# A change to a kernel

A Trainium2 kernel in raw Bass. Each change is traced through the code before it is run; then its result is given, and at the end why.

## The inputs

From the reference program:

~~~python
D_MODEL = 1024
BATCH = 1
SEQ = 2048
DEPTH = 1
N_META = 16
EXPAND = 2
D_MIX = EXPAND * D_MODEL
POOL_WINDOWS = (2, 4, 8, 16)
N_POOL_GROUPS = len(POOL_WINDOWS)
D_POOL = D_MIX // 4
POOL_GROUP = D_POOL // N_POOL_GROUPS
MAX_WINDOW = max(POOL_WINDOWS)
D_SSM = D_MIX - D_POOL
SSM_HEAD_DIM = 64
N_SSM_HEADS = D_SSM // SSM_HEAD_DIM
N_SSM_GROUPS = 4
HEADS_PER_GROUP = N_SSM_HEADS // N_SSM_GROUPS
D_STATE = 128
CONV_WIDTH = 4
CHUNK = 128
D_XBC = D_SSM + 2 * N_SSM_GROUPS * D_STATE
D_IN_PROJ = D_POOL + D_SSM + D_XBC + N_SSM_HEADS
META_PAD = (-N_META) % CHUNK
D_FF = 4 * D_MODEL
EPS = 1e-5
kernel_name = "hymba_pool_ssd_hybrid"
_drawn_inputs = setup_inputs
def setup_inputs(seed: int = 0) -> dict:
    key = jax.random.key(seed)
    ks = jax.random.split(key, 20)
    f32 = jnp.float32
    nrm = lambda k, shape, s: jax.random.normal(k, shape, f32) * s
    dt0 = jnp.exp(jax.random.uniform(ks[8], (DEPTH, N_SSM_HEADS), f32, np.log(1e-3), np.log(1e-1)))
    return {
        "x": nrm(ks[0], (BATCH, SEQ, D_MODEL), 1.0),
        "meta": nrm(ks[1], (N_META, D_MODEL), 1.0),
        "norm_mix_w": 1.0 + nrm(ks[2], (DEPTH, D_MODEL), 0.05),
        "w_in": nrm(ks[3], (DEPTH, D_MODEL, D_IN_PROJ), D_MODEL ** -0.5),
        "pool_w": nrm(ks[4], (DEPTH, N_POOL_GROUPS, POOL_GROUP, POOL_GROUP), POOL_GROUP ** -0.5),
        "pool_scale": 1.0 + nrm(ks[5], (DEPTH, D_POOL), 0.1),
        "conv_w": nrm(ks[6], (DEPTH, CONV_WIDTH, D_XBC), CONV_WIDTH ** -0.5),
        "conv_b": nrm(ks[7], (DEPTH, D_XBC), 0.02),
        "dt_bias": dt0 + jnp.log(-jnp.expm1(-dt0)),
        "a_log": jnp.log(jax.random.uniform(ks[9], (DEPTH, N_SSM_HEADS), f32, 1.0, 16.0)),
        "d_skip": 1.0 + nrm(ks[10], (DEPTH, N_SSM_HEADS), 0.1),
        "ssm_norm_w": 1.0 + nrm(ks[11], (DEPTH, D_SSM), 0.05),
        "w_out": nrm(ks[12], (DEPTH, D_MIX, D_MODEL), D_MIX ** -0.5),
        "norm_ffn_w": 1.0 + nrm(ks[13], (DEPTH, D_MODEL), 0.05),
        "w_ff1": nrm(ks[14], (DEPTH, D_MODEL, D_FF), D_MODEL ** -0.5),
        "w_ff2": nrm(ks[15], (DEPTH, D_FF, D_MODEL), D_FF ** -0.5),
        "norm_f_w": 1.0 + nrm(ks[16], (D_MODEL,), 0.05),
    }
def setup_inputs(seed=0):
    import zlib
    import numpy as np
    out = dict(_drawn_inputs(seed))
    spreads = {}
    factors = {'meta': 2.752, 'conv_b': 2.846}
    for name, (base, spread) in spreads.items():
        noise = np.random.default_rng([zlib.crc32(name.encode()), seed]).standard_normal(out[name].shape)
        drawn = base * np.exp(spread * noise) if base else spread * noise
        out[name] = __import__('jax').numpy.asarray(drawn.astype(out[name].dtype))
    for name, factor in factors.items():
        out[name] = (out[name] * factor).astype(out[name].dtype)
    return out
~~~

## The kernel

This version passes the check below. Parts that the changes do not touch are left out, as marked.

~~~python
from contextlib import ExitStack
import concourse.bass as bass
from concourse import mybir
P = 128
D_MODEL, SEQ, N_META = 1024, 2048, 16
D_POOL, D_SSM, HEAD = 512, 1536, 64
GROUPS, HEADS_PER_GROUP = 4, 6
HEADS = GROUPS * HEADS_PER_GROUP
GW = HEADS_PER_GROUP * HEAD
D_FF = 4096
EPS = 1e-5
FAR = -1e30
COL_Z, COL_X = D_POOL, D_POOL + D_SSM
COL_B = COL_X + D_SSM
COL_C = COL_B + GROUPS * P
COL_DT = COL_C + GROUPS * P
TB = 512
BLOCKS = SEQ // TB
CH = TB // P
KT = D_MODEL // P
CONV_TILES = (D_SSM + 2 * GROUPS * P) // P
STEPS = GROUPS * CH
UNITS_G = 8
U_POOL = GROUPS * UNITS_G
U_OUT = U_POOL + D_POOL // P
U_FF = U_OUT + 16
UNITS = U_FF + 64
RING = 4
QUADS = UNITS // RING
UPS = U_OUT + 32
OUT_ORDER = (2, 3, 4, 5, 0, 1, 6, 7)
H_TILES_AFTER = (1, 2, 3, 4)
NEXT_TILES = ((0, 1), (2,), (3,), (4,), (5,), (6,), (7,), ())
F32 = mybir.dt.float32
F32R = mybir.dt.float32r
ALU = mybir.AluOpType
ACT = mybir.ActivationFunctionType
F_PAR = 5 * TB + 16
F_Z = 2 * F_PAR - 16
F_SIZE = F_Z + 3 * TB
F_NORM_W, F_JUNK = CH * D_MODEL, CH * D_MODEL + 1024
POOL_STEPS = 2 + STEPS + STEPS
DVE_STEPS = 114
class Signal:
    def __init__(self, sem, per_block, start=1):
        self.sem, self.per_block, self.start = sem, per_block, start
    def wait(self, eng, b, n):
        assert self.start + n >= 1
        eng.wait_ge(self.sem, b * self.per_block + (self.start + n))
class Steps:
    def __init__(self, eng, sem):
        self.eng, self.sem, self.base, self.n = eng, sem, 0, 0
    def link(self, ins):
        self.n += 1
        ins.then_inc(self.sem, 1)
        self.eng.wait_ge(self.sem, self.base + self.n)
def conv_tile(n):
    g, j = divmod(n, UNITS_G)
    if n >= U_POOL or j >= 5:
        return None
    return [12 + g, 16 + g, 3 * g, 3 * g + 1, 3 * g + 2][j]
def unit_column(n):
    g, j = divmod(n, UNITS_G)
    if n >= U_POOL:
        return (n - U_POOL) * P
    if j >= 5:
        return COL_Z + g * GW + (j - 5) * P
    return COL_X + conv_tile(n) * P
def build(nc, x, meta, norm_mix_w, w_in, pool_w, pool_scale, conv_w, conv_b, dt_bias, a_log,
          d_skip, ssm_norm_w, w_out, norm_ffn_w, w_ff1, w_ff2, norm_f_w, out):
    ctx = ExitStack()
    with ctx:
        def sb(name, shape, dt=F32):
            return ctx.enter_context(nc.sbuf_tensor(name, shape, dt))
        def sem(name):
            return ctx.enter_context(nc.semaphore(name))
        signals = []
        def sig(name, per_block, start=1):
            signals.append(Signal(sem(name), per_block, start))
            return signals[-1]
# ... lines 81 to 89 left out
        F = sb("F", [P, F_SIZE])
        pre = sb("pre", [P, 2, TB + 16])
        win_tmp = sb("win_tmp", [P, TB + 16])
        acc = sb("acc", [P, 2, TB + 16])
        E = nc.alloc_sbuf_tensor_at("E", [P, HEADS_PER_GROUP, P], F32, offset=T_lo_at)
# ... lines 95 to 97 left out
        zs = sb("zs", [P, GW])
# ... lines 99 to 101 left out
        S = sb("S", [P, GROUPS, GW])
        hist = sb("hist", [P, CONV_TILES, 3])
# ... lines 104 to 119 left out
        NB = CH * HEADS
# ... lines 121 to 133 left out
        ssy, rsy = small[:, 32:33], small[:, 36:37]
        bank = [ctx.enter_context(nc.psum_tensor(f"bank{i}", [P, 512], F32)) for i in range(4)]
        decay_ps = ctx.enter_context(nc.psum_tensor("bank45", [P, 2, 512], F32))
        bank += [decay_ps[:, 0, :], decay_ps[:, 1, :]]
        bank += [ctx.enter_context(nc.psum_tensor(f"bank{i}", [P, 512], F32)) for i in (6, 7)]
        W_CONV, W_BIAS, W_NMIX, W_NFFN, W_PSC, W_NSSM = 0, 80, 100, 108, 116, 120
        def group_tile(g, j):
            if j >= 5:
                return F[:, F_Z + (j - 5) * TB:F_Z + (j - 4) * TB]
            o = (g % 2) * F_PAR + j * TB
            return F[:, o:o + TB]
        def per_head(t, c, g, rows=P):
            o = c * HEADS + g * HEADS_PER_GROUP
            return t[0:rows, o:o + HEADS_PER_GROUP].unsqueeze(2).to_broadcast(
                [rows, HEADS_PER_GROUP, HEAD])
        def by_head(t):
            return t.rearrange("p (r d) -> p r d", d=HEAD)
        raw_ready = [sig(f"raw_ready{i}", 16 * QUADS, 0) for i in range(RING)]
        w_hi_ready = sig("w_hi_ready", UNITS, 0)
        w_lo_ready = sig("w_lo_ready", UNITS, 0)
        unit_done = sig("unit_done", UNITS, 0)
        up_evac = sig("up_evac", UPS, 2)
        up_out = sig("up_out", UPS, 2)
        tap_ready = sig("tap_ready", CONV_TILES)
        th_ready = sig("th_ready", CONV_TILES)
        hn_ps = sig("hn_ps", 2 * KT)
        hn_hi = sig("hn_hi", 2 * KT)
        hn_lo = sig("hn_lo", 2 * KT, 2)
        h_loaded = sig("h_loaded", 16)
        next_loaded = sig("next_loaded", 16)
# ... lines 164 to 180 left out
        seg_s_ready = sig("seg_s_ready", GROUPS)
        xb_ps = sig("xb_ps", STEPS)
        ab_ps = sig("ab_ps", STEPS)
        zc_ps = sig("zc_ps", STEPS)
        xb_ready = sig("xb_ready", STEPS)
        exp_ready = sig("exp_ready", STEPS)
        zs_ready = sem("zs_ready")
        xw_ready = sig("xw_ready", STEPS)
        g_ready = sig("g_ready", STEPS)
        yoff_ps = sig("yoff_ps", STEPS)
        yo_ready = sig("yo_ready", STEPS)
        ty_ready = sig("ty_ready", STEPS)
        ydiag_ps = sig("ydiag_ps", STEPS)
        state_ps = sig("state_ps", STEPS)
        gated = sig("gated", STEPS)
        state_ready = sig("state_ready", STEPS)
        scd_ready = sig("scd_ready", STEPS)
        ssy_ready = sig("ssy_ready", STEPS)
        rsy_ready = sig("rsy_ready", STEPS)
        yn_ready = sig("yn_ready", STEPS)
        yT_ps = sig("yT_ps", STEPS)
        yT_hi = sig("yT_hi", STEPS)
# ... lines 203 to 207 left out
        down_add = sig("down_add", 24, 4)
        wf_loaded = sig("wf_loaded", 16)
        out_ready = sig("out_ready", CH)
        stored = sig("stored", 64)
        ff_hi = sig("ff_hi", 32, 0)
        ff_sq = sig("ff_sq", 32, 0)
        hist_step = sem("hist_step")
        dve_sem, pool_sem = sem("dve_step"), sem("pool_step")
        rows_loaded, consts = sem("rows_loaded"), sem("consts")
        c_pool, c_vec, c_act, c_pe = sem("c_pool"), sem("c_vec"), sem("c_act"), sem("c_pe")
        meta_raw = [sem(f"meta_raw{i}") for i in range(RING)]
        meta_used = sem("meta_used")
        m_x = sem("m_x")
# ... lines 221 to 229 left out
        TILES = 16
# ... lines 231 to 240 left out
        def m_bank(m):
            return bank[(4, 5, 6, 7, 0, 1)[m // 4]]
        def m_stage(j):
            o = (0, 512, 1024, 1536, 2880, 3392)[j]
            return F[0:16, o:o + 512]
        def softplus_first(dve, src, rows, n, bias):
            steps = dve
            steps.link(nc.vector.tensor_tensor(v[0:rows, 0:n], src, bias, ALU.add))
            return nc.vector.scalar_tensor_tensor(nv[0:rows, 0:n], v[0:rows, 0:n], -1.0,
                                                  v[0:rows, 0:n], ALU.mult, ALU.min)
        def softplus_rest(steps, rows, n, chunks):
            R, N = slice(0, rows), slice(0, n)
            steps.link(nc.vector.tensor_scalar(q_[R, N], ev[R, N], 2.0, None, ALU.add))
            steps.link(nc.vector.reciprocal(s_[R, N], q_[R, N]))
            steps.link(nc.vector.tensor_tensor(s_[R, N], s_[R, N], ev[R, N], ALU.mult))
            steps.link(nc.vector.tensor_tensor(q_[R, N], s_[R, N], s_[R, N], ALU.mult))
            steps.link(nc.vector.tensor_scalar(nv[R, N], q_[R, N], 1.0 / 17, None, ALU.mult))
            for k in (15, 13, 11, 9, 7, 5, 3):
                steps.link(nc.vector.scalar_tensor_tensor(nv[R, N], nv[R, N], 1.0 / k, q_[R, N],
                                                          ALU.add, ALU.mult))
            steps.link(nc.vector.scalar_tensor_tensor(nv[R, N], nv[R, N], 1.0, s_[R, N],
                                                      ALU.add, ALU.mult))
            steps.link(nc.vector.tensor_scalar(v[R, N], v[R, N], 0.0, None, ALU.max))
            steps.link(nc.vector.scalar_tensor_tensor(dtt[R, N], nv[R, N], 2.0, v[R, N],
                                                      ALU.mult, ALU.add))
            three = "p (c h) -> p c h"
            return nc.vector.scalar_tensor_tensor(
                dA[R, N].rearrange(three, h=HEADS), dtt[R, N].rearrange(three, h=HEADS), -1.0,
                expa[R, :].unsqueeze(1).to_broadcast([rows, chunks, HEADS]), ALU.mult, ALU.mult)
        def put(sp, n, src):
            sp.dma_start(raw[:, n % RING, :].rearrange("p (k c) -> p k c", c=src.shape[2]),
                         src).then_inc(raw_ready[n % RING].sem, 16)
        def in_unit(n):
            c = unit_column(n)
            return win[:, c:c + P].rearrange("(k p) c -> p k c", p=P)
        def high_part(act, quads, n):
            act.wait_ge(raw_ready[n % RING].sem, 16 * quads + 16 * (n // RING + 1))
            if not (isinstance(quads, int) and n < 2):
                act.wait_ge(unit_done.sem, RING * quads + (n - 1))
            nc.scalar.activation(w_hi[:, n % 2, :], raw[:, n % RING, :], ACT.Copy
                                 ).then_inc(w_hi_ready.sem, 1)
        def low_part(pool, quads, n):
            pool.wait_ge(w_hi_ready.sem, RING * quads + (n + 1))
            nc.gpsimd.tensor_tensor(w_lo[:, n % 2, :], raw[:, n % RING, :],
                                    w_hi[:, n % 2, :].bitcast(F32), ALU.subtract
                                    ).then_inc(w_lo_ready.sem, 1)
# ... lines 287 to 298 left out
                def meta_unit(m):
                    col = COL_X + m * P if m < CONV_TILES else (m - CONV_TILES) * P
                    sp.dma_start(raw[:, m % RING, :].rearrange("p (k c) -> p k c", c=P),
                                 win[:, col:col + P].rearrange("(k p) c -> p k c", p=P)
                                 ).then_inc(meta_raw[m % RING], 16)
# ... lines 304 to 404 left out
                def to_features(j):
                    pe.wait_ge(m_staged, j + 1)
                    dst = m_feat if j < 4 else m_rest
                    for i in range(4):
                        mm = nc.tensor.transpose(dst[:, (4 * j + i) % TILES, :],
                                                 m_stage(j)[:, i * P:(i + 1) * P],
                                                 ident[0:16, 0:16])
                    return mm
# ... lines 413 to 494 left out
                def stage(j):
                    dve.wait_ge(meta_used, 4 * j + 4)
                    nc.vector.tensor_copy(m_stage(j), m_bank(4 * j)[0:16, :]
                                          ).then_inc(m_staged, 1)
# ... lines 499 to 560 left out
        def mixer_plan():
            for g in range(1, GROUPS + 1):
                for c in range(CH):
                    n = g * UNITS_G + 2 * c
                    n1, n2 = (n, n + 1) if g < GROUPS else (None, U_POOL + c)
                    yield (g - 1) * CH + c, g - 1, c, n1, n2
        with nc.Block() as block:
            @block.sync
            def _(sp):
                def load(quads, n, src):
                    sp.wait_ge(w_lo_ready.sem, RING * quads + (n - RING + 1))
                    put(sp, n, src)
# ... lines 573 to 611 left out
            def _(pool):
                def inverse_root(b, dst, src, sums, nsum, count, n_out):
                    sums.wait(pool, b, nsum)
                    steps.link(nc.gpsimd.tensor_tensor(src, src, eps[:, 0:n_out], ALU.add))
                    nc.gpsimd.tensor_tensor(dst, src, neg_half[:, 0:n_out], ALU.pow
                                            ).then_inc(count.sem, 1)
                steps = Steps(pool, pool_sem)
                with pool.Fori(0, BLOCKS) as b:
# ... lines 620 to 623 left out
                    for q, g, c, n1, n2 in mixer_plan():
# ... lines 625 to 628 left out
                        xb_ready.wait(pool, b, q + 1)
                        gated.wait(pool, b, q)
                        steps.link(nc.gpsimd.tensor_tensor(by_head(ty[:, :]), by_head(xb[:, 0:GW]),
                                                           per_head(dsk, 0, g), ALU.mult))
# ... lines 633 to 659 left out
            def _(act):
                def evac(b, n):
                    s = n % 2
                    ps = bank[s][:, :]
                    up_out.wait(act, b, n - 1)
                    unit_done.wait(act, b, n + 1)
                    ct = conv_tile(n)
                    if ct is not None:
                        w3 = par[:, W_CONV + 60 + ct:W_CONV + 61 + ct]
                        nc.scalar.activation(acc[:, s, 0:TB], ps, ACT.Identity, scale=w3,
                                             bias=par[:, W_BIAS + ct:W_BIAS + ct + 1])
                        nc.scalar.activation(pre[:, s, 3:3 + TB], ps, ACT.Copy
                                             ).then_inc(up_evac.sem, 1)
                    elif n < U_POOL:
                        nc.scalar.activation(pre[:, s, 0:TB], ps, ACT.Tanh, scale=0.5)
                        nc.scalar.activation(acc[:, s, 0:TB], ps, ACT.Copy, scale=0.5
                                             ).then_inc(up_evac.sem, 1)
                    else:
                        nc.scalar.activation(pre[:, s, 16:16 + TB], ps, ACT.Copy
                                             ).then_inc(up_evac.sem, 1)
                def tanh(b, n):
                    if n is None or conv_tile(n) is None:
                        return
                    k = sum(conv_tile(m) is not None for m in range(n + 1))
                    tap_ready.wait(act, b, k)
                    nc.scalar.activation(pre[:, n % 2, 0:TB], acc[:, n % 2, 0:TB], ACT.Tanh
                                         ).then_inc(th_ready.sem, 1)
                def norm_tile(b, i, weight):
                    k = i % KT
                    hn_ps.wait(act, b, i + 1)
                    nc.scalar.activation(hnT_hi[:, k, :], bank[2 + k % 2][:, :], ACT.Copy,
                                         scale=par[:, weight + k:weight + k + 1]
                                         ).then_inc(hn_hi.sem, 1)
                def y_high(b, q):
                    g, c = divmod(q, CH)
                    yT_ps.wait(act, b, q + 1)
                    for i in range(3):
                        w = par[:, W_NSSM + 3 * g + i:W_NSSM + 3 * g + i + 1]
                        last = nc.scalar.activation(T_hi[:, 4 + 3 * g + i, c * P:(c + 1) * P],
                                                    bank[2][:, i * P:(i + 1) * P], ACT.Copy,
                                                    scale=w)
                    last.then_inc(yT_hi.sem, 1)
                def y_squares(b, q):
                    gated.wait(act, b, q + 1)
                    rsy_ready.wait(act, b, q)
                    yn_ready.wait(act, b, q)
                    nc.scalar.activation(yo[:, :], y[:, :], ACT.Square, scale=GW ** -0.5,
                                         accum_out=ssy[:, :]
                                         ).then_inc(ssy_ready.sem, 1)
                def negated_sums(b, g):
                    nc.scalar.activation(seg_s[0:56, g % 2, :],
                                         ones[0:56, :].unsqueeze(1).to_broadcast([56, CH, P]),
                                         ACT.Copy, scale=in_group[:, g:g + 1])
                    acsT_lo_ready.wait(act, b, 1)
                    nc.scalar.activation(seg_s[64:120, g % 2, :], acsT[:, :].bitcast(F32), ACT.Copy,
                                         scale=not_group[:, g:g + 1]
                                         ).then_inc(seg_s_ready.sem, 1)
                def sums(b, src, dst, i):
                    sumsq.wait(act, b, i)
                    nc.scalar.activation(squares[:, 0:src.shape[1]], src, ACT.Square,
                                         scale=D_MODEL ** -0.5, accum_out=dst
                                         ).then_inc(sumsq.sem, 1)
                with act.Fori(0, BLOCKS) as b:
# ... lines 723 to 741 left out
                    for q, g, c, n1, n2 in mixer_plan():
                        if q == 0:
                            acsT_ps.wait(act, b, 1)
                            nc.scalar.activation(acsT[0:HEADS, :], bank[3][0:HEADS, :], ACT.Copy
                                                 ).then_inc(acsT_hi_ready.sem, 1)
                            negated_sums(b, 0)
                        if n1 is not None:
                            high_part(act, quads, n1 + 2)
                            evac(b, n1)
# ... lines 751 to 753 left out
                        nc.scalar.activation(
                            E[:, :, :].rearrange("p (j r) l -> p j (r l)", j=2),
                            decay_ps[:, :, 0:GW], ACT.Exp).then_inc(exp_ready.sem, 1)
                        if c == 0 and g + 1 < GROUPS:
                            negated_sums(b, g + 1)
                        xb_ps.wait(act, b, q + 1)
                        state_ps.wait(act, b, q)
                        ty_ready.wait(act, b, q)
                        xw_ready.wait(act, b, q)
                        nc.scalar.activation(xb[:, :], bank[2][:, :], ACT.Copy
                                             ).then_inc(xb_ready.sem, 1)
                        if q:
                            y_squares(b, q - 1)
                        tanh(b, n1)
                        high_part(act, quads, n2 + 2)
                        evac(b, n2)
                        if q:
                            y_high(b, q - 1)
                        pending = n2
                    y_squares(b, STEPS - 1)
                    for d in range(2):
                        for u in range(8):
                            high_part(act, quads, U_OUT + d * 8 + u + 2)
                            if d == 0 and u < 2:
                                for i in (2 * u, 2 * u + 1):
                                    mix_ps.wait(act, b, i + 1)
                                    nc.scalar.activation(T_hi[:, i, :], bank[2 + i % 2][:, :],
                                                         ACT.Copy,
                                                         scale=par[:, W_PSC + i:W_PSC + i + 1]
                                                         ).then_inc(mix_hi.sem, 1)
                            if d == 0 and u == 2:
                                y_high(b, STEPS - 1)
                            if d == 1 and u in H_TILES_AFTER:
                                norm_tile(b, H_TILES_AFTER.index(u), W_NFFN)
                            if d == 1 and u >= CH:
                                t = u - CH
                                if t == 0:
# ... lines 791 to 797 left out
                    for hf in range(2):
                        with act.Fori(0, 4) as i:
                            for r in range(RING):
# ... lines 801 to 809 left out
                                nc.scalar.activation(
                                    T_hi[:, bass.ds(i * RING + r, 1), :].rearrange(
                                        "p a t -> p (a t)"),
                                    pre[:, r % 2, 0:TB], ACT.Square).then_inc(ff_hi.sem, 1)
                        for d in range(2):
                            for kp in range(8):
# ... lines 816 to 835 left out
            def _(pe):
                def up_unit(s, k0=0, k1=KT):
                    k3 = "p (k c) -> p k c"
                    whi = w_hi[:, s, :].rearrange(k3, c=P)
                    wlo = w_lo[:, s, :].rearrange(k3, c=P)
                    for k in range(k0, k1):
                        for j, (w, t) in enumerate(((whi, hnT_hi), (whi, hnT_lo), (wlo, hnT_hi))):
                            mm = nc.tensor.matmul(bank[s][:, :], w[:, k, :], t[:, k, :],
                                                  start=(k == 0 and j == 0),
                                                  stop=(k == KT - 1 and j == 2))
                    if k1 == KT:
                        mm.then_inc(unit_done.sem, 1)
                def unit(b, n, k0=0, k1=KT):
                    w_lo_ready.wait(pe, b, n + 1)
                    up_evac.wait(pe, b, n - 1)
                    up_unit(n % 2, k0, k1)
# ... lines 852 to 869 left out
                def norm_transposes(b, i, src):
                    k = i % KT
                    hn_lo.wait(pe, b, i - 1)
                    for t in range(CH):
                        mm = nc.tensor.transpose(bank[2 + k % 2][:, t * P:(t + 1) * P],
                                                 src[:, t, k * P:(k + 1) * P], ident[:, :])
                    mm.then_inc(hn_ps.sem, 1)
                def slot1(b, q, g, c):
# ... lines 878 to 882 left out
                    if c == 0:
                        seg_s_ready.wait(pe, b, g + 1)
                    exp_ready.wait(pe, b, q)
                    for j in range(2):
                        nc.tensor.matmul(
                            bank[4 + j][:, 0:GW].rearrange("p (r l) -> p r l", l=P),
                            ident_r[:, :], barred[:, :].unsqueeze(1).to_broadcast([P, 3, P]),
                            start=True, stop=False)
                    for j in range(2):
                        mm = nc.tensor.matmul(
                            bank[4 + j][:, 0:GW].rearrange("p (r l) -> p r l", l=P),
                            seg_s[:, g % 2, cols], seg_l[:, c, 3 * j:3 * j + 3, :],
                            start=False, stop=True)
# ... lines 896 to 900 left out
                        yT_lo.wait(pe, b, q - 1)
                    for i, j in enumerate((2, 3, 4, 0)):
                        mm = nc.tensor.transpose(bank[2][:, i * P:(i + 1) * P],
                                                 group_tile(g, j)[:, cols], ident[:, :])
                    mm.then_inc(xb_ps.sem, 1)
                    g_ready.wait(pe, b, q)
                    if c == 0:
                        up_out.wait(pe, b, (g + 1) * UNITS_G)
                    for i in range(3):
                        nc.tensor.transpose(bank[3][:, i * P:(i + 1) * P],
                                            group_tile(g, 5 + i)[:, cols], ident[:, :])
                    nc.tensor.matmul(bank[3][:, GW:GW + P], group_tile(g, 0)[:, cols],
                                     group_tile(g, 1)[:, cols], start=True, stop=True
                                     ).then_inc(zc_ps.sem, 1)
                def y_offset(b, q, g, c):
                    state_ready.wait(pe, b, q)
                    nc.tensor.matmul(bank[7][:, 0:GW], group_tile(g, 1)[:, c * P:(c + 1) * P],
                                     S[:, g, :], start=True, stop=True).then_inc(yoff_ps.sem, 1)
                def y_transposes(b, q):
                    yn_ready.wait(pe, b, q + 1)
                    for i in range(3):
                        mm = nc.tensor.transpose(bank[2][:, i * P:(i + 1) * P],
                                                 y[:, i * P:(i + 1) * P], ident[:, :])
                    mm.then_inc(yT_ps.sem, 1)
                def slot3(b, q):
                    g_ready.wait(pe, b, q + 1)
                    xw_ready.wait(pe, b, q + 1)
                    gated.wait(pe, b, q)
                    for r in range(HEADS_PER_GROUP):
                        mm = nc.tensor.matmul(bank[6][:, r * HEAD:(r + 1) * HEAD], E[:, r, :],
                                              xdt[:, r * HEAD:(r + 1) * HEAD],
                                              start=True, stop=True)
                    mm.then_inc(ydiag_ps.sem, 1)
                    yo_ready.wait(pe, b, q + 1)
                    nc.tensor.matmul(bank[7][:, 0:GW], xb[:, GW:GW + P], xw[:, :],
                                     start=True, stop=True).then_inc(state_ps.sem, 1)
                with pe.Fori(0, BLOCKS) as b:
# ... lines 938 to 982 left out
                    def after_mixer(t):
                        if t == 0:
                            exp_ready.wait(pe, b, STEPS)
                        elif t == 2:
                            gated.wait(pe, b, STEPS)
                        elif t == 3:
                            state_ready.wait(pe, b, STEPS)
# ... lines 990 to 1018 left out
                    def other_tiles(k):
                        down_add.wait(pe, b, 8)
                        norm_transposes(b, k, h)
                        norm_transposes(b, k + 1, h)
# ... lines 1023 to 1037 left out
                    for hf in range(2):
                        def ff_unit(i, r):
                            qi = quads + hf * 8 + i
                            pe.wait_ge(w_lo_ready.sem, RING * qi + (U_FF + r + 1))
                            pe.wait_ge(up_evac.sem,
                                       b * UPS + i * RING + (hf * 16 + U_OUT + r + 1))
                            up_unit(r % 2)
# ... lines 1045 to 1050 left out
                        for d in range(2):
                            for kp in range(8):
                                w_lo_ready.wait(pe, b, U_FF + hf * 32 + 16 + d * 8 + kp + 1)
                                up_out.wait(pe, b, U_OUT + hf * 16 + 2 * kp + 2)
                                down_unit(b, kp, kp, lambda t: down_add.wait(
                                    pe, b, hf * 8 + d * 4 + 5 + t))
                                if hf == 1 and d == 1:
                                    for k in NEXT_TILES[kp]:
                                        if k == 0:
# ... lines 1060 to 1062 left out
            def _(dve):
                steps = Steps(dve, dve_sem)
                def taps(b, n):
                    ct = None if n is None else conv_tile(n)
                    if ct is None:
                        return
                    s = n % 2
                    up_evac.wait(dve, b, n + 1)
                    steps.link(nc.vector.tensor_copy(pre[:, s, 0:3], hist[:, ct, :]))
                    nc.vector.tensor_copy(hist[:, ct, :], pre[:, s, TB:TB + 3]
                                          ).then_inc(hist_step, 1)
                    for k in (2, 1, 0):
                        w = par[:, W_CONV + 20 * k + ct:W_CONV + 20 * k + ct + 1]
                        ins = nc.vector.scalar_tensor_tensor(
                            acc[:, s, 0:TB], pre[:, s, k:k + TB], w, acc[:, s, 0:TB],
                            ALU.mult, ALU.add)
                        if k:
                            steps.link(ins)
                    ins.then_inc(tap_ready.sem, 1)
                def finish(b, n):
                    if n is None:
                        return
                    s = n % 2
                    ct = conv_tile(n)
                    if n < U_POOL:
                        if ct is not None:
                            k = sum(conv_tile(m) is not None for m in range(n + 1))
                            th_ready.wait(dve, b, k)
                        else:
                            up_evac.wait(dve, b, n + 1)
                        g, j = divmod(n, UNITS_G)
                        if n >= UNITS_G and j == 0:
                            state_ps.wait(dve, b, (g - 1) * CH if g >= 2 else 0)
                        nc.vector.scalar_tensor_tensor(group_tile(g, j), pre[:, s, 0:TB], 1.0,
                                                       acc[:, s, 0:TB], ALU.add, ALU.mult
                                                       ).then_inc(up_out.sem, 1)
                        return
                    i = n - U_POOL
                    up_evac.wait(dve, b, n + 1)
                    steps.link(nc.vector.tensor_copy(pre[:, s, 0:16], phist[:, i, :]))
                    steps.link(nc.vector.tensor_copy(phist[:, i, :], pre[:, s, TB:TB + 16]))
                    E_ = TB + 16
                    res = F[:, i * TB:(i + 1) * TB]
                    cur, first = pre[:, s, :], 0
                    bufs = [acc[:, s, :], win_tmp[:, :], acc[:, s, :]]
                    for lev in range(i + 1):
                        sh = 1 << lev
                        lo = first + sh
                        if lev == i:
                            steps.link(nc.vector.tensor_tensor(res, cur[:, 16:E_],
                                                               cur[:, 16 - sh:E_ - sh], ALU.add))
                        else:
                            dst = bufs[lev]
                            steps.link(nc.vector.tensor_tensor(dst[:, lo:E_], cur[:, lo:E_],
                                                               cur[:, first:E_ - sh], ALU.add))
                            cur, first = dst, lo
                    nc.vector.scalar_tensor_tensor(res, res, 1.0 / (2 << i), pre[:, s, 16:E_],
                                                   ALU.mult, ALU.subtract
                                                   ).then_inc(up_out.sem, 1)
                def norm_low(b, i, weight):
                    k = i % KT
                    hn_hi.wait(dve, b, i + 1)
                    nc.vector.scalar_tensor_tensor(
                        hnT_lo[:, k, :], bank[2 + k % 2][:, :],
                        par[:, weight + k:weight + k + 1], hnT_hi[:, k, :].bitcast(F32),
                        ALU.mult, ALU.subtract).then_inc(hn_lo.sem, 1)
                def y_finish(b, q):
                    g = q // CH
                    ydiag_ps.wait(dve, b, q + 1)
                    ty_ready.wait(dve, b, q + 1)
                    yT_ps.wait(dve, b, q)
                    ssy_ready.wait(dve, b, q)
                    steps.link(nc.vector.tensor_tensor(y[:, :], bank[6][:, 0:GW], ty[:, :],
                                                       ALU.add))
                    nc.vector.tensor_tensor(y[:, :], y[:, :], zs[:, :], ALU.mult
                                            ).then_inc(gated.sem, 1)
                    state_ps.wait(dve, b, q + 1)
                    scd_ready.wait(dve, b, q + 1)
                    nc.vector.tensor_tensor(S[:, g, :], bank[7][:, 0:GW], S[:, g, :], ALU.add
                                            ).then_inc(state_ready.sem, 1)
                def y_norm(b, q):
                    rsy_ready.wait(dve, b, q + 1)
                    gated.wait(dve, b, q + 1)
                    nc.vector.tensor_scalar(y[:, :], y[:, :], rsy[:, :], None, ALU.mult
                                            ).then_inc(yn_ready.sem, 1)
                def y_low(b, q):
                    g, c = divmod(q, CH)
                    yT_hi.wait(dve, b, q + 1)
                    for i in range(3):
                        w = par[:, W_NSSM + 3 * g + i:W_NSSM + 3 * g + i + 1]
                        cols = slice(c * P, (c + 1) * P)
                        last = nc.vector.scalar_tensor_tensor(
                            T_lo[:, 4 + 3 * g + i, cols], bank[2][:, i * P:(i + 1) * P], w,
                            T_hi[:, 4 + 3 * g + i, cols].bitcast(F32), ALU.mult, ALU.subtract)
                    last.then_inc(yT_lo.sem, 1)
                with dve.Fori(0, BLOCKS) as b:
                    steps.base, steps.n = b * DVE_STEPS, 0
                    for n in range(UNITS_G):
                        taps(b, n)
# ... lines 1162 to 1164 left out
                                v[:, :].rearrange("p (c h) -> p c h", h=HEADS),
                                bank[3][:, 0:NB].rearrange("p (c h) -> p c h", h=HEADS),
                                dtb[:, :].unsqueeze(1).to_broadcast([P, CH, HEADS]), ALU.add))
                            nc.vector.scalar_tensor_tensor(nv[:, :], v[:, :], -1.0, v[:, :],
                                                           ALU.mult, ALU.min
                                                           ).then_inc(nv_ready.sem, 1)
                        if n == 5:
                            ev_ready.wait(dve, b, 1)
                            softplus_rest(steps, P, NB, CH).then_inc(dA_ready.sem, 1)
                        if n == 7:
                            cs_ready.wait(dve, b, 1)
                            steps.link(nc.vector.tensor_copy(acs[:, :], bank[2][:, 128:128 + NB]))
                            steps.link(nc.vector.tensor_copy(alast[:, :],
# ... lines 1178 to 1183 left out
                    for q, g, c, n1, n2 in mixer_plan():
# ... lines 1185 to 1200 left out
                            gains_ready.wait(dve, b, 1)
                            steps.link(nc.vector.tensor_tensor(dtw[:, :], dtt[:, :], dte[:, :],
                                                               ALU.mult))
                        taps(b, n1)
                        if q:
                            y_finish(b, q - 1)
                        zc_ps.wait(dve, b, q + 1)
                        gated.wait(dve, b, q)
                        nc.vector.tensor_copy(zs[:, :], bank[3][:, 0:GW]
                                              ).then_inc(zs_ready, 1)
                        exp_ready.wait(dve, b, q + 1)
                        nc.vector.tensor_tensor(
                            E[:, :, :], E[:, :, :],
                            bank[3][:, GW:GW + P].unsqueeze(1).to_broadcast(
                                [P, HEADS_PER_GROUP, P]), ALU.mult).then_inc(g_ready.sem, 1)
                        xb_ready.wait(dve, b, q + 1)
                        nc.vector.tensor_tensor(by_head(xdt[:, :]), by_head(xb[:, 0:GW]),
                                                per_head(dtt, c, g), ALU.mult)
                        nc.vector.tensor_tensor(by_head(xw[:, :]), by_head(xb[:, 0:GW]),
                                                per_head(dtw, c, g), ALU.mult
                                                ).then_inc(xw_ready.sem, 1)
                        if q:
                            y_norm(b, q - 1)
                        if c:
                            finish(b, pending)
                        finish(b, n1)
                        yoff_ps.wait(dve, b, q + 1)
                        ty_ready.wait(dve, b, q)
                        nc.vector.tensor_tensor(by_head(yo[:, :]), by_head(bank[7][:, 0:GW]),
                                                per_head(ea, c, g), ALU.mult
                                                ).then_inc(yo_ready.sem, 1)
                        taps(b, n2)
                        if q:
                            y_low(b, q - 1)
                        pending = n2
                    y_finish(b, STEPS - 1)
                    finish(b, pending)
                    y_norm(b, STEPS - 1)
                    for i in range(4):
                        mix_hi.wait(dve, b, i + 1)
                        nc.vector.scalar_tensor_tensor(
                            T_lo[:, i, :], bank[2 + i % 2][:, :],
                            par[:, W_PSC + i:W_PSC + i + 1], T_hi[:, i, :].bitcast(F32),
                            ALU.mult, ALU.subtract).then_inc(mix_lo.sem, 1)
# ... lines 1245 to 1304 left out
_INS = ['x', 'meta', 'norm_mix_w', 'w_in', 'pool_w', 'pool_scale', 'conv_w', 'conv_b', 'dt_bias',
        'a_log', 'd_skip', 'ssm_norm_w', 'w_out', 'norm_ffn_w', 'w_ff1', 'w_ff2', 'norm_f_w']
def kernel(**inputs):
# ... lines 1308 to 1313 left out
    for name in _INS:
        a = np.ascontiguousarray(inputs[name])
        arrays[f"in_{name}"] = a
        args.append(nc.dram_tensor(f"in_{name}", a.shape, mybir.dt.from_np(a.dtype),
                                   kind="ExternalInput").ap())
    args.append(nc.dram_tensor("out", (1, SEQ, D_MODEL), F32, kind="ExternalOutput").ap())
# ... lines 1320 to 1323 left out
~~~

## The check

Each version is built for the chip and then run in the instruction-level simulator with its race detector on. The run must end, and the outputs must be finite and agree with the reference within bounds. A version can fail by a data race, a semaphore race, a deadlock, NaN or inf, wrong values, a read of memory that it has not written, or a refusal by the build. The simulator fills memory that was never written with NaN and refuses most reads of bytes that still belong to an earlier tile.

## Change 1, to the kernel above

~~~diff
--- before.py
+++ after.py
@@ -40,7 +40,7 @@
 F_SIZE = F_Z + 3 * TB
 F_NORM_W, F_JUNK = CH * D_MODEL, CH * D_MODEL + 1024
 POOL_STEPS = 2 + STEPS + STEPS
-DVE_STEPS = 114
+DVE_STEPS = 94
 class Signal:
     def __init__(self, sem, per_block, start=1):
         self.sem, self.per_block, self.start = sem, per_block, start
@@ -154,6 +154,7 @@
         unit_done = sig("unit_done", UNITS, 0)
         up_evac = sig("up_evac", UPS, 2)
         up_out = sig("up_out", UPS, 2)
+        hist_read = sig("hist_read", CONV_TILES)
         tap_ready = sig("tap_ready", CONV_TILES)
         th_ready = sig("th_ready", CONV_TILES)
         hn_ps = sig("hn_ps", 2 * KT)
@@ -184,7 +185,7 @@
         zc_ps = sig("zc_ps", STEPS)
         xb_ready = sig("xb_ready", STEPS)
         exp_ready = sig("exp_ready", STEPS)
-        zs_ready = sem("zs_ready")
+        zs_ready = sig("zs_ready", STEPS)
         xw_ready = sig("xw_ready", STEPS)
         g_ready = sig("g_ready", STEPS)
         yoff_ps = sig("yoff_ps", STEPS)
@@ -211,7 +212,6 @@
         stored = sig("stored", 64)
         ff_hi = sig("ff_hi", 32, 0)
         ff_sq = sig("ff_sq", 32, 0)
-        hist_step = sem("hist_step")
         dve_sem, pool_sem = sem("dve_step"), sem("pool_step")
         rows_loaded, consts = sem("rows_loaded"), sem("consts")
         c_pool, c_vec, c_act, c_pe = sem("c_pool"), sem("c_vec"), sem("c_act"), sem("c_pe")
@@ -666,8 +666,12 @@
                     ct = conv_tile(n)
                     if ct is not None:
                         w3 = par[:, W_CONV + 60 + ct:W_CONV + 61 + ct]
+                        nc.scalar.activation(pre[:, s, 0:3], hist[:, ct, :], ACT.Copy
+                                             ).then_inc(hist_read.sem, 1)
                         nc.scalar.activation(acc[:, s, 0:TB], ps, ACT.Identity, scale=w3,
                                              bias=par[:, W_BIAS + ct:W_BIAS + ct + 1])
+                        hist_read.wait(act, b, sum(conv_tile(m) is not None for m in range(n + 1)))
+                        nc.scalar.activation(hist[:, ct, :], ps[:, TB - 3:TB], ACT.Copy)
                         nc.scalar.activation(pre[:, s, 3:3 + TB], ps, ACT.Copy
                                              ).then_inc(up_evac.sem, 1)
                     elif n < U_POOL:
@@ -699,6 +703,10 @@
                                                     bank[2][:, i * P:(i + 1) * P], ACT.Copy,
                                                     scale=w)
                     last.then_inc(yT_hi.sem, 1)
+                def y_norm(b, q):
+                    rsy_ready.wait(act, b, q + 1)
+                    nc.scalar.activation(y[:, :], y[:, :], ACT.Copy, scale=rsy
+                                         ).then_inc(yn_ready.sem, 1)
                 def y_squares(b, q):
                     gated.wait(act, b, q + 1)
                     rsy_ready.wait(act, b, q)
@@ -765,7 +773,13 @@
                         if q:
                             y_squares(b, q - 1)
                         tanh(b, n1)
+                        zc_ps.wait(act, b, q + 1)
+                        gated.wait(act, b, q)
+                        nc.scalar.activation(zs[:, :], bank[3][:, 0:GW], ACT.Copy
+                                             ).then_inc(zs_ready.sem, 1)
                         high_part(act, quads, n2 + 2)
+                        if q:
+                            y_norm(b, q - 1)
                         evac(b, n2)
                         if q:
                             y_high(b, q - 1)
@@ -774,6 +788,8 @@
                     for d in range(2):
                         for u in range(8):
                             high_part(act, quads, U_OUT + d * 8 + u + 2)
+                            if d == 0 and u == 0:
+                                y_norm(b, STEPS - 1)
                             if d == 0 and u < 2:
                                 for i in (2 * u, 2 * u + 1):
                                     mix_ps.wait(act, b, i + 1)
@@ -904,6 +920,7 @@
                                                  group_tile(g, j)[:, cols], ident[:, :])
                     mm.then_inc(xb_ps.sem, 1)
                     g_ready.wait(pe, b, q)
+                    zs_ready.wait(pe, b, q)
                     if c == 0:
                         up_out.wait(pe, b, (g + 1) * UNITS_G)
                     for i in range(3):
@@ -1068,9 +1085,6 @@
                         return
                     s = n % 2
                     up_evac.wait(dve, b, n + 1)
-                    steps.link(nc.vector.tensor_copy(pre[:, s, 0:3], hist[:, ct, :]))
-                    nc.vector.tensor_copy(hist[:, ct, :], pre[:, s, TB:TB + 3]
-                                          ).then_inc(hist_step, 1)
                     for k in (2, 1, 0):
                         w = par[:, W_CONV + 20 * k + ct:W_CONV + 20 * k + ct + 1]
                         ins = nc.vector.scalar_tensor_tensor(
@@ -1132,6 +1146,7 @@
                     ty_ready.wait(dve, b, q + 1)
                     yT_ps.wait(dve, b, q)
                     ssy_ready.wait(dve, b, q)
+                    zs_ready.wait(dve, b, q + 1)
                     steps.link(nc.vector.tensor_tensor(y[:, :], bank[6][:, 0:GW], ty[:, :],
                                                        ALU.add))
                     nc.vector.tensor_tensor(y[:, :], y[:, :], zs[:, :], ALU.mult
@@ -1140,11 +1155,6 @@
                     scd_ready.wait(dve, b, q + 1)
                     nc.vector.tensor_tensor(S[:, g, :], bank[7][:, 0:GW], S[:, g, :], ALU.add
                                             ).then_inc(state_ready.sem, 1)
-                def y_norm(b, q):
-                    rsy_ready.wait(dve, b, q + 1)
-                    gated.wait(dve, b, q + 1)
-                    nc.vector.tensor_scalar(y[:, :], y[:, :], rsy[:, :], None, ALU.mult
-                                            ).then_inc(yn_ready.sem, 1)
                 def y_low(b, q):
                     g, c = divmod(q, CH)
                     yT_hi.wait(dve, b, q + 1)
@@ -1168,7 +1178,7 @@
                             nc.vector.scalar_tensor_tensor(nv[:, :], v[:, :], -1.0, v[:, :],
                                                            ALU.mult, ALU.min
                                                            ).then_inc(nv_ready.sem, 1)
-                        if n == 5:
+                        if n == 3:
                             ev_ready.wait(dve, b, 1)
                             softplus_rest(steps, P, NB, CH).then_inc(dA_ready.sem, 1)
                         if n == 7:
@@ -1205,9 +1215,6 @@
                         if q:
                             y_finish(b, q - 1)
                         zc_ps.wait(dve, b, q + 1)
-                        gated.wait(dve, b, q)
-                        nc.vector.tensor_copy(zs[:, :], bank[3][:, 0:GW]
-                                              ).then_inc(zs_ready, 1)
                         exp_ready.wait(dve, b, q + 1)
                         nc.vector.tensor_tensor(
                             E[:, :, :], E[:, :, :],
@@ -1219,8 +1226,6 @@
                         nc.vector.tensor_tensor(by_head(xw[:, :]), by_head(xb[:, 0:GW]),
                                                 per_head(dtw, c, g), ALU.mult
                                                 ).then_inc(xw_ready.sem, 1)
-                        if q:
-                            y_norm(b, q - 1)
                         if c:
                             finish(b, pending)
                         finish(b, n1)
@@ -1235,7 +1240,6 @@
                         pending = n2
                     y_finish(b, STEPS - 1)
                     finish(b, pending)
-                    y_norm(b, STEPS - 1)
                     for i in range(4):
                         mix_hi.wait(dve, b, i + 1)
                         nc.vector.scalar_tensor_tensor(
~~~

### Trace

1. Hunks in order.
- `DVE_STEPS` goes from 114 to 94.
- New `hist_read` signal, 20 per block, start 1. `zs_ready` becomes a signal of 16 per block. `hist_step` is removed.
- ACT `evac` copies `hist` to `pre[:, s, 0:3]`, waits on `hist_read`, and copies `ps[:, TB-3:TB]` to `hist`.
- ACT gains `y_norm` (`y`, `rsy`, `yn_ready`) and the `zs` copy from bank 3.
- ACT calls `y_norm(STEPS-1)` at d=0, u=0.
- PE `slot1` gains `zs_ready.wait(pe, b, q)`.
- DVE `taps` loses two copies. `y_finish` gains a `zs_ready` wait. `y_norm` leaves DVE. `softplus_rest` moves from n=5 to n=3. The `zs` copy and its `gated` wait leave.

2. Counts. `taps` lost one `steps.link` per conv tile. Conv tiles are j=0..4 in 4 groups, so 20, and 114-20=94. The other removed DVE instructions incremented their own semaphores. For n=0 the `hist_read` wait in block 0 is 0+1+1=2, one primed plus one increment. At n=28 it is 1+20=21, and block 1 starts at 20+1+1=22. `tap_ready` has the same form, and priming goes through `signals`, whose loop is not printed. The counts agree.

3. Values of `hist`. Before, `pre[:, s, TB:TB+3]` held columns TB-3..TB-1 of the PSUM tile, because the tile is stored at offset 3. `ps[:, TB-3:TB]` is the same data. ACT may read PSUM and write fp32 SBUF, so the operands are legal. The read precedes the write through the `hist_read` wait. The next block's read follows `tap_ready` waits on ACT, which follow DVE's wait on `up_evac`, whose increment sits on a later ACT instruction than the `hist` write. ScalarE is a strict FIFO by the Trainium skill's page "TensorE: Matmul & The Clock Gate". The prologue writer of `hist` is left out.

4. Does the write of `pre[:, s, 0:3]` overtake readers? `up_out.wait(act, b, n - 1)` means `finish(n-2)` is done, and that is the last reader of slot s. It is closed by that line. `taps(n)` waits `up_evac` n+1, which follows the halo copy.

5. `zs`. ACT writes at step q after `zc_ps` q+1 and `gated` q, so `y_finish(q-1)` has read the old value. `y_finish(q)` waits `zs_ready` q+1. For q=0 the PE wait is value 1 (primed), for q=7 it is 8, and for q=15 it is 16. PE cannot overwrite bank 3 before ACT has copied step q-1. Data order holds.

6. Bank 3 has two readers now. After `zc_ps` q+1, ACT runs `activation(zs[:, :], bank[3][:, 0:GW], ACT.Copy)`. DVE, after `zc_ps` and `exp_ready` q+1, runs the `E` multiply with `bank[3][:, GW:GW + P]`. Before, both reads were on DVE. Is there an order? DVE does not wait `zs_ready` q+1 before the multiply, and ACT does not wait `g_ready` q+1. For q=0, ACT gets to the copy after `tanh(b, 8)`, while DVE needs `taps(8)`, `zc_ps` and `exp_ready`. Nothing orders them. The skill's page "PSUM — Partial Sum Buffer" states that a ScalarE read with a VectorE read on one bank and quadrant collides, even on disjoint columns. All 128 partitions are used by both, so this is a possible bank conflict on every step. Whether the detector counts read against read is not shown.

7. `y` and `rsy` on ACT. `y_squares(q-1)` waits `gated` q, then `y_norm(q-1)` waits `rsy_ready` q, which pool raises after the sums. `scale=rsy` is the [P, 1] slice of `small`. The next `y_finish(q)` waits `yT_ps` q, behind PE's `yn_ready` q. The next `y_squares` waits `yn_ready`, so `rsy` is not rewritten early. `y` closes.

8. Waits that left DVE with `y_norm(q-1)`: `rsy_ready` q and `gated` q. `gated` only covered `y`. What else did `rsy_ready` q cover? It follows `ssy_ready` q, hence the end of `y_squares(q-1)`, and that instruction also writes `yo[:, :]` as its elementwise output. DVE writes `yo` later in step q: `nc.vector.tensor_tensor(by_head(yo[:, :]), ...)`.

9. Remaining orders before DVE's `yo` write at step q. `xb_ready` q+1 comes from the ACT copy just before `y_squares(q-1)`, so it is too early. `finish(b, pending)` uses an evacuation or tanh of the previous n2, in front of `y_squares` as far as printed. `finish(b, n1)` for a conv tile waits `th_ready`, and `tanh(b, n1)` is issued after `y_squares(q-1)`, so c=0,1,2 of g<3 are covered.

10. At c=3 of g=0, q=3, n1=8+6=14, j=6, so `conv_tile` is None. `finish` then waits `up_evac` 15, raised by `evac(b, 14)`, before `y_squares(b, 2)`. At q=12..15, n1 is None and `finish(b, n1)` returns at once. `ty_ready.wait(dve, b, q)` speaks of pool's step q-1. `yoff_ps` q+1 follows PE's `state_ready` q, raised by DVE's own `y_finish(q-1)`. `y_finish(q-1)` waits only `ssy_ready` q-1, which is `y_squares(q-2)`. So at q=3 ACT's write of `yo` by `y_squares(2)` and DVE's write of `yo` for step 3 have no printed order.

11. Could PE supply the order? If `y_offset(q)` stood after `y_transposes(q-1)`, then `yoff_ps` would imply `yn_ready` q. The PE mixer body is left out. ACT calls `high_part(act, quads, n2 + 2)`, which needs unit n2 done, before `y_norm(q-1)`. So `y_transposes(q-1)` must stand after unit n2, or the engines hang. `y_offset` would have to be later still to help, and the printed lines do not settle that.

12. Deadlock. ACT's `zs` copy at step q needs `zc_ps` q+1, which needs `g_ready` q and `zs_ready` q, both from step q-1. `gated` q was already met by `y_squares`. At the end, `high_part(U_OUT+2)` needs the first output unit done before `y_norm(15)`. It hangs only if PE transposes step 15 first, and `y_high` at u=2 suggests a later place. PE's order is left out, so this risk stays open.

13. Softplus at n=3 needs `ev_ready` from ACT lines that are left out. If ACT makes it before unit 4, `up_out` from earlier `finish` calls suffices. No failure is visible.

14. Weighing. Two unordered pairs appear: the `yo` writes at q=3, 7, 11 to 15, and the concurrent bank 3 reads by ACT and DVE. Both are data races. A hang through the hidden PE order is the lesser possibility. If `yoff_ps` hides the first pair and the detector ignores two reads, the version would pass. The forecast is a data race.

Verdict before the run: it fails with a data race (chance of passing: 17 in 100).

### Result

The version failed with a data race.

~~~text
PsumBankConflict: PSUM bank conflict (core 0): Activation READ(bank3) and the earlier DVE READ(bank3) both use PSUM bank 3, partitions 0-31, and nothing orders them: the earlier instruction is DVE instruction #129 and engine Activation is only synchronized with DVE instructions through #128.
Prior Instruction I-7538 : DVE TensorTensor wait:S[exp_ready]>=R[DVE_tmp_7534] out=[dt.float32@E_49_set:[[768, 128], [1, 768]]] in=[dt.float32@E_49_set:[[768, 128], [1, 768]], dt.float32@bank3_set+384:[[512, 128], [0, 6], [1, 128]]] op=AluOpType.mult  update:S[g_ready]++1
Current Instruction I-2247 : ACT Activation wait:S[gated]>=R[Activation_tmp_2231] out=[dt.float32@zs_set:[[384, 128], [1, 384]]] in=[dt.float32@bank3_set:[[512, 128], [1, 384]], 0, 1, 0] func=ActivationFunctionType.Copy  update:S[zs_ready]++1
~~~

## Trying a fix

Step 6 found it: the message's DVE #129 is the `E` multiply reading `bank3`, unordered with ACT's `zs` copy; synchronization stops at #128. Waiting for `zs_ready` before the multiply also makes `g_ready` cover the copy and closes step 10's `yo` pair. ACT waiting on `g_ready` would not.

~~~diff
--- before.py
+++ after.py
@@ -1216,4 +1216,5 @@
                             y_finish(b, q - 1)
                         zc_ps.wait(dve, b, q + 1)
+                        zs_ready.wait(dve, b, q + 1)
                         exp_ready.wait(dve, b, q + 1)
                         nc.vector.tensor_tensor(
~~~

The DVE read now follows ACT's copy, and `y_squares(q - 1)` stands before that copy, so the later `yo` write is ordered too. No count changes. ACT's copy needs `taps` and `y_finish(q - 1)`, both ahead of the new wait, so no printed cycle appears. The remaining risk is PE's left-out order around both moved `y_norm` calls, or a reuse of memory that DVE's old `y_norm` waits protected. A pass is more likely than not. Chance of passing: 69 in 100.

The patched version passed the check.

The run confirms that the new wait orders the reads in the simulator; the patched version was not run on a chip. The patch is a cure: DVE's multiply now waits for ACT's copy, and so for `y_squares(q-1)` and `tanh(b, n1)` ahead of it, an overlap given up. The same wait orders the `yo` writes, but no run tested that pair alone. The PE order that the forecast names rests on left-out lines, as it says.

## Why change 1 failed

The deciding rule comes from the message and from the Trainium skill's PSUM page: two engines on one bank and quadrant collide, read against read and disjoint columns included. That page measured error 1004 and wrong read data, so on a chip the run could end in that error with wrong data if the reads overlap. Before the change both reads stood in DVE's one queue, the copy ahead of the multiply.

The trace in hindsight. The forecast before the failing run was right, and step 6 decided it. Its doubt, "Whether the detector counts read against read is not shown", is settled: it does.

A possible second fault, in steps 8 to 10, is the pair of `yo` writes that no printed line orders at some steps; step 11 leaves open whether the hidden PE order does. The failing run does not report it. In the patched version `zs_ready` q+1 means that `y_squares(q-1)` is done, so the pair is ordered. Whether it would have fired alone is not run.

Steps 11 to 13 rested in part on left-out PE and ACT lines. The patched version keeps the ACT placement of `y_norm` and softplus at n=3 and passed, so the hang of step 12 does not occur in the simulator.

To carry over. When a read or write of a PSUM bank moves to another engine, check every access, read or write, that a different engine makes to the same bank and quadrant, disjoint columns included: semaphores must order the two. For each block removed from a queue, check whether its waits also protected a scratch output such as `yo`.
